# A change to a kernel

A Trainium2 kernel in Tile. Each change is traced through the code before it is run; then its result is given, and at the end why.

## The inputs

From the reference program:

~~~python
D_MODEL = 1024
BATCH = 1
SEQ = 256
DEPTH = 1
CHUNK = 64
CONV_CH = D_MODEL
CONV_K = 31
D_INNER = 2 * D_MODEL
HEAD_DIM = 64
N_HEADS = D_INNER // HEAD_DIM
N_GROUPS = 8
HEADS_PER_GROUP = N_HEADS // N_GROUPS
D_STATE = 128
SSM_CONV_K = 4
XBC_CH = D_INNER + 2 * N_GROUPS * D_STATE
FFN_HIDDEN = ((8 * D_MODEL // 3 + 255) // 256) * 256
RMS_EPS = 1e-6
LN_EPS = 1e-5
OFF_Z = 2 * CONV_CH
OFF_XBC = OFF_Z + D_INNER
OFF_DT = OFF_XBC + XBC_CH
OFF_GATE = OFF_DT + N_HEADS
IN_COLS = OFF_GATE + 2 * D_MODEL
LRU_HEADS = 16
LRU_HEAD_DIM = 64
D_LRU = LRU_HEADS * LRU_HEAD_DIM
SC_GROUPS = 8
SC_GROUP_DIM = 64
D_SC = SC_GROUPS * SC_GROUP_DIM
D_MIX = D_LRU + D_SC
D_IN = 2 * D_LRU + 3 * D_SC
LRU_CONV_WIDTH = 4
SC_CONV_WIDTH = 3
RG_C = 8.0
D_FF = 3 * D_MODEL
FFN_CONV_WIDTH = 3
EPS = 1e-6
_drawn_inputs = setup_inputs
def setup_inputs(seed=0):
    out = dict(first_inputs(seed))
    for name, value in second_inputs(seed + 1).items():
        if name != "x":
            out[name + "_2"] = value
    return out
def setup_inputs(seed=0):
    import zlib
    import numpy as np
    out = dict(_drawn_inputs(seed))
    spreads = {}
    factors = {'gate_b': 8.0,
     'glu_b': 4.783,
     'conv_ln_b': 5.726,
     'conv_pw_b': 3.452,
     'ssm_conv_b': 2.689,
     'norm1_g_2': 5.926,
     'lru_conv_b_2': 27.568,
     'lru_ba_2': 64.0,
     'lru_bx_2': 64.0,
     'norm2_g_2': 46.376,
     'final_g_2': 7.493}
    for name, (base, spread) in spreads.items():
        noise = np.random.default_rng([zlib.crc32(name.encode()), seed]).standard_normal(out[name].shape)
        drawn = base * np.exp(spread * noise) if base else spread * noise
        out[name] = jnp.asarray(drawn.astype(out[name].dtype))
    for name, factor in factors.items():
        out[name] = (out[name] * factor).astype(out[name].dtype)
    return out
~~~

## The kernel

This version passes the check below.

~~~python
from collections import deque
from contextlib import ExitStack, contextmanager
from functools import partial
import concourse.bass as bass
import concourse.tile as tile
from concourse import mybir
from concourse._compat import with_exitstack
F32 = mybir.dt.float32
F32R = mybir.dt.float32r
BF16 = mybir.dt.bfloat16
AF = mybir.ActivationFunctionType
ALU = mybir.AluOpType
PSUM = bass.MemoryType.PSUM
P = 128
T = 256
DM = 1024
FH = 2816
DFF = 3072
RMS_EPS = 1e-6
LN_EPS = 1e-5
OFF_Z, OFF_XBC, OFF_DT, OFF_GATE = 2048, 4096, 8192, 8224
AHEAD = 1
UBUFS = 36
NPROD = 4
LATER = 100.0
RATE = 1.5
DELAY = 4
XLATE = 0.0
SOON = 20.0
TOL = 100.0
TABLE_US = 3.0
COLS = [
    ("mix_pre_g", 8), ("glu_b", 16), ("conv_dw_w", 31 * 8), ("conv_dw_b", 8),
    ("conv_ln_g", 8), ("conv_ln_b", 8), ("conv_pw_b", 8), ("ssm_conv_w", 4 * 32),
    ("ssm_conv_b", 32), ("gate_b", 16), ("d_skip", 16), ("ssm_norm_g", 16),
    ("dt_bias", 1), ("a_log", 1),
    ("lru_conv_w_2", 4 * 8), ("lru_conv_b_2", 8), ("lru_ba_2", 8), ("lru_bx_2", 8),
    ("lru_lambda_2", 8), ("sc_conv_w_2", 3 * 4), ("ffn_conv_w_2", 3 * 48),
]
COFF, _n = {}, 0
for _name, _w in COLS:
    COFF[_name] = _n
    _n += _w
NCOL = _n
K8 = [(0, 4), (4, 4)]
K12 = [(8, 4), (0, 4), (4, 4)]
K22 = [(0, 2)] + [(k, 4) for k in range(2, 22, 4)]
K24 = [(k, 4) for k in range(0, 24, 4)]
K_ID, K_LOW, K_MASK, K_E, K_SEL, K_N = 0, 128, 256, 384, 416, 432
def free_size(ap):
    n = 1
    for d in ap.shape[1:]:
        n *= d
    return n
def cost_ns(eng, method, args, kw):
    out = args[0]
    n = free_size(out)
    if eng == "pe":
        if method == "transpose":
            return 0.8333 * n
        lhs = args[1]
        if lhs.dtype == BF16:
            return 0.4167 * n
        if lhs.dtype == F32R:
            return (0.4167 if n >= 256 else 1.6667) * n
        return (1.6667 if free_size(lhs) > 64 else 0.9) * n
    if eng == "act":
        t = (51 if args[1].space == PSUM else 93) + 0.8333 * n
        t += 93 * sum(isinstance(kw.get(k), bass.AP) for k in ("bias", "scale"))
        return t + (92 if "accum_out" in kw else 0)
    if eng == "dve":
        if method == "scalar_tensor_tensor":
            return (129 if isinstance(args[2], bass.AP) else 67) + 1.042 * n
        if method == "tensor_scalar":
            return (129 if isinstance(args[2], bass.AP) else 67) + 0.52 * n
        if method in ("tensor_copy", "memset"):
            return 67 + 0.52 * n
        return 67 + (6.3 if method == "reciprocal" else 1.042) * n
    return 100 + 0.9 * n
class Op:
    __slots__ = ("i", "eng", "ns", "calls", "prio", "deps", "tiles", "func", "dma", "new")
class Recorder:
    LATENCY = 130.0
    TABLES = {AF.Exp: 1, AF.Sigmoid: 2, AF.Silu: 3, AF.Gelu_apprx_tanh: 4, AF.Sqrt: 5}
    def __init__(self, nc):
        self.nc, self.ops, self.clock, self.offset, self.group = nc, [], 0.0, 0.0, None
        self.seen, self.open = {}, False
        self.tensors = {}
    def engine(self, key, eng):
        return Engine(self, key, eng)
    @contextmanager
    def shift(self, us):
        old, self.offset = self.offset, self.offset + us
        yield
        self.offset = old
    @contextmanager
    def block(self):
        self.open, self.group = True, None
        yield
        self.open, self.group = False, None
    def region(self, ap):
        t = ap.tensor
        row = 1
        for d in t.shape[1:]:
            row *= d
        if ap.space == PSUM:
            return (0, 128, 0, row)
        p, f = divmod(ap.offset, row)
        last = f + sum((n - 1) * s for s, n in ap.ap[1:])
        return (p, p + ap.ap[0][1], f, last + 1)
    def add(self, key, eng, method, args, kw):
        outs = [args[0]] + ([kw["accum_out"]] if "accum_out" in kw else [])
        ins = [x for x in (*args[1:], *(v for k, v in kw.items() if k != "accum_out")) if isinstance(x, bass.AP)]
        dma = method == "dma_start"
        ns = 60.0 if dma else cost_ns(key, method, args, kw)
        if self.open and self.group is not None:
            op = self.group
            op.ns += ns
        else:
            op = Op()
            op.i, op.eng, op.ns, op.calls, op.deps, op.tiles = len(self.ops), key, ns, [], set(), set()
            op.prio = self.clock + self.offset
            op.func = args[2] if key == "act" and not dma else None
            op.dma = 0
            self.ops.append(op)
            self.group = op
        if dma:
            op.dma = 4 * free_size(args[0]) * args[0].shape[0]
        op.calls.append((eng, method, args, kw))
        if key == "pe":
            self.clock += ns / 1000
        for aps, w in ((ins, False), (outs, True)):
            for ap in aps:
                t = ap.tensor
                if not hasattr(t, "tag_meta"):
                    continue
                self.tensors[t.name] = t
                op.tiles.add(t.name)
                r = self.region(ap)
                kept = []
                for o, q, ow in self.seen.setdefault(t.name, []):
                    hit = q[0] < r[1] and r[0] < q[1] and q[2] < r[3] and r[2] < q[3]
                    if hit and (w or ow) and o != op.i:
                        op.deps.add(o)
                    inside = r[0] <= q[0] and q[1] <= r[1] and r[2] <= q[2] and q[3] <= r[3]
                    if not (w and inside):
                        kept.append((o, q, ow))
                if (op.i, r, w) not in kept:
                    kept.append((op.i, r, w))
                self.seen[t.name] = kept
    def schedule(self):
        ops = self.ops
        succ, wait = [[] for _ in ops], [len(o.deps) for o in ops]
        for o in ops:
            for d in o.deps:
                succ[d].append(o.i)
        users, order, slots, where = {}, {}, {}, {}
        for o in ops:
            o.new = []
            for t in sorted(o.tiles):
                if t not in users:
                    tag = self.tensors[t].tag
                    slots.setdefault(tag, [0.0] * self.tensors[t].tag_meta.bufs)
                    where[t] = tag
                    order.setdefault(tag, []).append(t)
                    o.new.append(t)
                users[t] = users.get(t, 0) + 1
        ready, end, start = [0.0] * len(ops), [0.0] * len(ops), [0.0] * len(ops)
        placed, last_use = set(), {}
        free = {}
        able = {}
        for o in ops:
            able.setdefault(o.eng, set())
            free[o.eng] = 0.0
            if not wait[o.i]:
                able[o.eng].add(o.i)
        table, dma_free, left = 0, 0.0, len(ops)
        out = []
        def slot_time(o):
            s = 0.0
            for tag in {where[t] for t in o.new}:
                mine = [t for t in o.new if where[t] == tag]
                earlier = order[tag].index(mine[0])
                if len(slots[tag]) < earlier + len(mine):
                    return None
                s = max(s, sorted(slots[tag])[len(mine) - 1])
            return s
        while left:
            best = None
            for e, ids in able.items():
                cand = []
                for i in ids:
                    o = ops[i]
                    s = max(free[e], ready[i])
                    if best is not None and s > best[0] + TOL:
                        continue
                    if o.new:
                        q = slot_time(o)
                        if q is None:
                            continue
                        s = max(s, q)
                    cand.append((s, i))
                if not cand:
                    continue
                m = min(cand)[0]
                pick = None
                for s, i in cand:
                    if s <= m + TOL:
                        o = ops[i]
                        p = o.prio
                        if e == "act" and o.func in self.TABLES and self.TABLES[o.func] != table:
                            p += TABLE_US
                        if pick is None or (p, i) < pick[:2]:
                            pick = (p, i, s)
                if best is None or pick[2] < best[0]:
                    best = (pick[2], pick[1], e)
            if best is None:
                raise RuntimeError("no instruction can be placed")
            s, i, e = best
            o = ops[i]
            ns = o.ns
            if e == "act":
                f = self.TABLES.get(o.func)
                if f is not None and f != table:
                    table, ns = f, ns + 1283
                elif o.func == AF.Tanh and table in (0, 5):
                    table, ns = 1, ns + 1283
            start[i], free[e] = s, s + ns
            end[i] = s + ns
            if o.dma:
                dma_free = max(dma_free, s + 1500) + o.dma / 360
                end[i] = dma_free + 500
            able[e].discard(i)
            for t in o.new:
                tag = where[t]
                slots[tag].remove(min(slots[tag]))
                order[tag].remove(t)
            for t in o.tiles:
                users[t] -= 1
                last_use[t] = max(last_use.get(t, 0.0), end[i])
                if not users[t]:
                    slots[where[t]].append(last_use[t] + 50)
            for j in succ[i]:
                lat = 0.0 if ops[j].eng == e == "pe" else self.LATENCY
                ready[j] = max(ready[j], end[i] + lat)
                wait[j] -= 1
                if not wait[j]:
                    able[ops[j].eng].add(j)
            out.append(o)
            left -= 1
        self.span = max(end)
        return out
    def issue(self, call):
        eng, method, args, kw = call
        return getattr(eng, method)(*args, **kw)
    def run(self, tc):
        with tc.manual_schedule():
            for o in self.schedule():
                for call in o.calls:
                    self.issue(call)
class Engine:
    def __init__(self, rec, key, eng):
        self.rec, self.key, self.eng = rec, key, eng
    def __getattr__(self, method):
        return partial(self.put, method)
    def put(self, method, *args, **kw):
        self.rec.add(self.key, self.eng, method, args, kw)
@with_exitstack
def block_kernel(ctx: ExitStack, tc: tile.TileContext, a: dict, out: bass.AP):
    nc = tc.nc
    rec = Recorder(nc)
    act, dve, pe = rec.engine("act", nc.scalar), rec.engine("dve", nc.vector), rec.engine("pe", nc.tensor)
    sync, pool = rec.engine("sp", nc.sync), rec.engine("pool", nc.gpsimd)
    cp = ctx.enter_context(tc.tile_pool(name="cp", bufs=1))
    wp = ctx.enter_context(tc.tile_pool(name="wp", bufs=3))
    hp = ctx.enter_context(tc.tile_pool(name="hp", bufs=4))
    bp = ctx.enter_context(tc.tile_pool(name="bp", bufs=7))
    tp = ctx.enter_context(tc.tile_pool(name="tp", bufs=9))
    sp = ctx.enter_context(tc.tile_pool(name="sp", bufs=16))
    up = ctx.enter_context(tc.tile_pool(name="up", bufs=UBUFS))
    pa = ctx.enter_context(tc.tile_pool(name="pa", bufs=4, space=PSUM))
    pm = ctx.enter_context(tc.tile_pool(name="pm", bufs=4, space=PSUM))
    cnt = [0]
    def nm(s):
        cnt[0] += 1
        return f"{s}{cnt[0]}"
    def u(dt=F32, shape=(P, 2, T)):
        return up.tile(list(shape), dt, tag="u", name=nm("u"))
    def big(dt=F32, shape=(P, DM)):
        return bp.tile(list(shape), dt, tag="b", name=nm("b"))
    def row(dt=F32, shape=(64, T)):
        return tp.tile(list(shape), dt, tag="t", name=nm("t"))
    def small(n):
        return sp.tile([P, n], F32, tag="s", name=nm("s"))
    def acc():
        return pa.tile([P, 2, T], F32, tag="acc", name=nm("acc"))
    def misc(shape=(P, 2, T), dt=F32):
        return pm.tile(list(shape), dt, tag="m", name=nm("m"))
    def flat(t):
        return t.rearrange("p a b -> p (a b)")
    units = []
    def cols_unit(w, k0, nk, c0):
        units.append((nk, [(slice(0, 512), w[k0 * P:(k0 + nk) * P, c0:c0 + 512])]))
    def pair_unit(w, k0, nk, c0, c1):
        units.append((nk, [
            (slice(0, 256), w[k0 * P:(k0 + nk) * P, c0:c0 + 256]),
            (slice(256, 512), w[k0 * P:(k0 + nk) * P, c1:c1 + 256]),
        ]))
    w_in, w_in_2 = a["w_in"], a["w_in_2"]
    for g in range(4):
        for k in (0, 4):
            pair_unit(w_in, k, 4, 256 * g, 1024 + 256 * g)
    def w_in_group(c):
        for k in (0, 4):
            cols_unit(w_in, k, 4, c)
    for g in range(4):
        w_in_group(OFF_XBC + 2048 + 512 * g)
    for g in range(4):
        w_in_group(OFF_Z + 512 * g)
        w_in_group(OFF_XBC + 512 * g)
    for g in range(4):
        w_in_group(OFF_GATE + 512 * g)
    for g in range(2):
        for k in (0, 4, 8, 12):
            cols_unit(a["ssm_out_w"], k, 4, 512 * g)
    for g in range(2):
        for k in (0, 4):
            cols_unit(a["conv_pw_w"], k, 4, 512 * g)
    for k in (0, 4):
        for c in range(2):
            cols_unit(a["w_out"], k, 4, 512 * c)
    for g in range(11):
        for k in (0, 4):
            pair_unit(a["w_gate_up"], k, 4, 256 * g, FH + 256 * g)
    for k, n in K22:
        for c in range(2):
            cols_unit(a["w_down"], k, n, 512 * c)
    for c in (1024, 0, 512, 2560, 3072, 2048, 1536):
        for k in (0, 4):
            cols_unit(w_in_2, k, 4, c)
    for k, n in K12:
        for c in range(2):
            cols_unit(a["w_out_2"], k, n, 512 * c)
    for g in range(12):
        for k in (0, 4):
            pair_unit(a["w_up_2"], k, 4, 256 * g, DFF + 256 * g)
    for k, n in K24:
        for c in range(2):
            cols_unit(a["w_down_2"], k, n, 512 * c)
    wt = {}
    issued, taken = [0], [0]
    def ahead(n):
        while issued[0] < min(n, len(units)):
            i = issued[0]
            nk, parts = units[i]
            raw = wp.tile([P, 4, 512], F32, tag="raw", name=f"raw{i}")
            hi = wp.tile([P, 4, 512], F32R, tag="hi", name=f"hi{i}")
            lo = wp.tile([P, 4, 512], F32R, tag="lo", name=f"lo{i}")
            for cs, src in parts:
                sync.dma_start(raw[:, :nk, cs], src.rearrange("(k p) c -> p k c", p=P))
            act.activation(hi[:, :nk], raw[:, :nk], AF.Copy)
            dve.tensor_tensor(lo[:, :nk], raw[:, :nk], hi[:, :nk].bitcast(F32), ALU.subtract)
            wt[i] = (hi, lo, nk)
            issued[0] += 1
    def take():
        i = taken[0]
        taken[0] += 1
        ahead(i + 1 + AHEAD)
        return wt.pop(i)
    steps, credit = deque(), [0.0]
    def hook():
        credit[0] += RATE
        while steps and credit[0] >= 1.0:
            steps.popleft()()
            credit[0] -= 1.0
        credit[0] = min(credit[0], RATE)
    def mm3(ps, lh, ll, rh, rl, start, stop):
        pe.matmul(ps, lh, rh, start=start, stop=False, skip_group_check=True)
        pe.matmul(ps, ll, rh, start=False, stop=False, skip_group_check=True)
        pe.matmul(ps, lh, rl, start=False, stop=stop, skip_group_check=True)
    def a_group(h, nu):
        ps = (acc(), acc())
        for i in range(nu):
            hi, lo, nk = take()
            last = i == nu - 1
            for c in range(4):
                cs = slice(c * P, (c + 1) * P)
                o = ps[c // 2][:, c % 2]
                with rec.block():
                    for k in range(nk):
                        hh, hl = h[4 * i + k]
                        s0 = i == 0 and k == 0 and c % 2 == 0
                        pe.matmul(o, hi[:, k, cs], hh, start=s0, stop=False, skip_group_check=True)
                        pe.matmul(o, hi[:, k, cs], hl, start=False, stop=False, skip_group_check=True)
                with rec.block():
                    for k in range(nk):
                        pe.matmul(o, lo[:, k, cs], h[4 * i + k][0], start=False, stop=last and k == nk - 1, skip_group_check=True)
                hook()
        return ps
    def b_part(o, w, h, k0, t, first, last):
        hi, lo, nk = w
        ts = slice(t * P, (t + 1) * P)
        with rec.block():
            for k in range(nk):
                hh, hl = h[k0 + k]
                pe.matmul(o, hh[:, ts], hi[:, k], start=first and k == 0, stop=False, skip_group_check=True)
                pe.matmul(o, hl[:, ts], hi[:, k], start=False, stop=False, skip_group_check=True)
        with rec.block():
            for k in range(nk):
                pe.matmul(o, h[k0 + k][0][:, ts], lo[:, k], start=False, stop=last and k == nk - 1, skip_group_check=True)
    def b_pair(h):
        w = [take(), take()]
        ps = [flat(acc()) for _ in range(2)]
        for t in range(2):
            for i in range(2):
                b_part(ps[t], w[i], h, 4 * i, t, i == 0, i == 1)
        return ps
    def b_all(h, k_units, done):
        ps = [[flat(acc()) for _ in range(2)] for _ in range(2)]
        for i, (k0, _) in enumerate(k_units[:-1]):
            for c in range(2):
                w = take()
                for t in range(2):
                    b_part(ps[t][c], w, h, k0, t, i == 0, False)
        w = [take(), take()]
        warm = small(1)
        act.activation(warm, w[0][0][:, 0, 0:1].bitcast(F32), AF.Sqrt, scale=0.0)
        for t in range(2):
            for c in range(2):
                b_part(ps[t][c], w[c], h, k_units[-1][0], t, False, True)
            done(t, ps[t])
    def split(src):
        hi, lo = u(F32R), u(F32R)
        act.activation(hi, src, AF.Copy)
        dve.tensor_tensor(lo, src, hi.bitcast(F32), ALU.subtract)
        return [(hi[:, i], lo[:, i]) for i in range(2)]
    def new_h():
        hi = [hp.tile([P, 4, T], F32R, tag="h", name=nm("h")) for _ in range(2)]
        lo = [hp.tile([P, 4, T], F32R, tag="h", name=nm("h")) for _ in range(2)]
        return hi, lo, [(hi[k // 4][:, k % 4], lo[k // 4][:, k % 4]) for k in range(8)]
    xt = [big(), big()]
    kc = cp.tile([P, K_N], F32, name="kc")
    pc = cp.tile([P, NCOL], F32, name="pc")
    for t in range(2):
        sync.dma_start(xt[t], a["x"][t * P:(t + 1) * P, :])
    act.dma_start(kc, a["consts"])
    act.dma_start(pc, a["cols"])
    def col(name, i, rows=P):
        return pc[:rows, COFF[name] + i:COFF[name] + i + 1]
    ident = kc[:, K_ID:K_ID + P]
    low = kc[:, K_LOW:K_LOW + P]
    ones = cp.tile([P, P], F32, name="ones")
    dve.memset(ones, 1.0)
    eps = cp.tile([P, 3], F32, name="eps")
    dve.memset(eps[:, 0:1], RMS_EPS)
    dve.memset(eps[:, 1:2], LN_EPS)
    dve.memset(eps[:, 2:3], 4.0 * RMS_EPS)
    idb = cp.tile([P, P], BF16, name="idb")
    mkb = cp.tile([P, 2, P], BF16, name="mkb")
    er = cp.tile([64, 32], F32R, name="er")
    def rstd_of(ss, n, scale, e=0):
        sd, rs = small(n), small(n)
        act.activation(sd, ss, AF.Sqrt, bias=eps[:, e:e + 1], scale=scale)
        dve.reciprocal(rs, sd)
        return rs
    def sum_sq(dst, src):
        junk = u(F32, (P, 512))
        act.activation(junk, src, AF.Square, accum_out=dst)
    def norm_col(parts, e=0):
        ss, s1 = small(2), small(1)
        for c in range(2):
            sum_sq(ss[:, c:c + 1], parts[c])
        dve.tensor_tensor(s1, ss[:, 0:1], ss[:, 1:2], ALU.add)
        return rstd_of(s1, 1, 1.0 / DM, e)
    def diag(rs):
        d = row(F32, (P, P))
        dve.tensor_scalar(d, ident, rs, None, ALU.mult)
        return d
    def put_t(src, hi, lo, c, t, dg=None):
        ps = misc((P, 4, P))
        ts = slice(t * P, (t + 1) * P)
        for k in range(4):
            x = src[:, k * P:(k + 1) * P]
            if dg is None:
                pe.transpose(ps[:, k], x, ident)
            else:
                pe.matmul(ps[:, k], x, dg, start=True, stop=True, skip_group_check=True)
        act.activation(hi[c][:, :, ts], ps, AF.Copy)
        dve.tensor_tensor(lo[c][:, :, ts], ps, hi[c][:, :, ts].bitcast(F32), ALU.subtract)
    def softplus(dst, v, mk):
        e, rc, z, z2, q, mx = mk(), mk(), mk(), mk(), mk(), mk()
        act.activation(e, v, AF.Abs)
        act.activation(e, e, AF.Exp, scale=-1.0)
        dve.tensor_scalar(rc, e, 2.0, None, ALU.add)
        dve.reciprocal(rc, rc)
        dve.tensor_tensor(z, e, rc, ALU.mult)
        dve.tensor_tensor(z2, z, z, ALU.mult)
        dve.tensor_scalar(q, z2, 1.0 / 15.0, None, ALU.mult)
        for c in (13.0, 11.0, 9.0, 7.0, 5.0, 3.0):
            dve.scalar_tensor_tensor(q, q, 1.0 / c, z2, ALU.add, ALU.mult)
        dve.scalar_tensor_tensor(q, q, 1.0, z, ALU.add, ALU.mult)
        dve.tensor_scalar(mx, v, 0.0, None, ALU.max)
        dve.scalar_tensor_tensor(dst, q, 2.0, mx, ALU.mult, ALU.add)
    def load_row(name):
        r = big()
        sync.dma_start(r, a[name].to_broadcast([P, DM]))
        return r
    ahead(AHEAD)
    hi, lo, h = new_h()
    ss = small(2)
    act.activation(big(), xt[0], AF.Square, accum_out=ss[:, 0:1])
    dve.scalar_tensor_tensor(big(), xt[1], 1.0, xt[1], ALU.mult, ALU.mult, accum_out=ss[:, 1:2])
    rs = rstd_of(ss, 2, 1.0 / DM)
    dg = [diag(rs[:, t:t + 1]) for t in range(2)]
    for c2 in range(4):
        ps = misc()
        for c in range(2):
            for t in range(2):
                pe.matmul(ps[:, c, t * P:(t + 1) * P], xt[t][:, (2 * c2 + c) * P:(2 * c2 + c + 1) * P], dg[t],
                          start=True, stop=True, skip_group_check=True)
        for c in range(2):
            k = 2 * c2 + c
            g = col("mix_pre_g", k)
            act.activation(h[k][0], ps[:, c], AF.Identity, scale=g)
            dve.scalar_tensor_tensor(h[k][1], ps[:, c], g, h[k][0].bitcast(F32), ALU.mult, ALU.subtract)
    dve.tensor_copy(idb, ident)
    for r in range(2):
        dve.tensor_copy(mkb[:, r], kc[:, K_MASK:K_MASK + P])
    act.activation(er, kc[:64, K_E:K_E + 32], AF.Copy)
    wd, wdh, wdl = big(F32, (P, 8, P)), big(F32R, (P, 8, P)), big(F32R, (P, 8, P))
    pool.memset(wd, 0.0)
    for r in range(2):
        sync.dma_start(wd[:, :, 32 * r:32 * r + 32], w_in[:, OFF_DT:OFF_DT + 32].rearrange("(k p) c -> p k c", p=P))
    act.activation(wdh, wd, AF.Copy)
    dve.tensor_tensor(wdl, wd, wdh.bitcast(F32), ALU.subtract)
    ps = misc()
    for k in range(8):
        mm3(ps[:, 0], wdh[:, k], wdl[:, k], h[k][0], h[k][1], k == 0, k == 7)
    dv, dt, adt, acs = row(), row(), row(), row()
    act.activation(dv, ps[:64, 0], AF.Identity, bias=col("dt_bias", 0, 64))
    softplus(dt, dv, row)
    an = small(1)
    act.activation(an[:64], col("a_log", 0, 64), AF.Exp)
    dve.tensor_scalar(adt, dt, an[:64], -1.0, ALU.mult, ALU.mult)
    for c in range(2):
        cs = slice(c * P, (c + 1) * P)
        dve.tensor_tensor_scan(acs[:, cs], ones[:64], adt[:, cs], 0.0, ALU.mult, ALU.add)
    ah = row(F32R)
    act.activation(ah, acs, AF.Copy)
    st = cp.tile([64, 3, P], F32R, name="st")
    for seg, c in ((0, 1), (1, 0), (2, 1)):
        cs = slice(c * P, (c + 1) * P)
        dve.tensor_copy(st[:32, seg], ah[:32, cs].bitcast(F32))
        dve.tensor_tensor(st[32:64, seg], acs[32:64, cs], ah[32:64, cs].bitcast(F32), ALU.subtract)
    ps = misc((P, 6, 32))
    for i, (src, c) in enumerate(((dt, 0), (dt, 1), (acs, 1), (acs, 0), (adt, 0))):
        pe.transpose(ps[:, i], src[:32, c * P:(c + 1) * P], ident[:32, :32])
    tok = cp.tile([P, 5, 32], F32, name="tok")
    dve.tensor_copy(tok, ps[:, :5])
    bias = cp.tile([P, 3, 32], F32, name="bias")
    dve.tensor_scalar(bias[:, 0:2], tok[:, 2:4], -1.0, None, ALU.mult)
    ps = misc((P, 1, 32))
    pe.matmul(ps[:, 0], low, tok[:, 4], start=True, stop=True)
    dve.tensor_copy(bias[:, 2], ps[:, 0])
    cv, v = [], []
    def tap(k, ct):
        y, x = cv[ct // 2][:, ct % 2], v[ct // 2][:, ct % 2]
        w = col("conv_dw_w", 31 * ct + k)
        if k == 30:
            act.activation(y, x, AF.Identity, scale=w, bias=col("conv_dw_b", ct))
        else:
            s = 30 - k
            dve.scalar_tensor_tensor(y[:, s:], x[:, :T - s], w, y[:, s:], ALU.mult, ALU.add)
    def tap2(k, i):
        s = 30 - k
        pr = u()
        for c in range(2):
            act.activation(pr[:, c, s:], v[i][:, c, :T - s], AF.Copy, scale=col("conv_dw_w", 31 * (2 * i + c) + k))
        dve.tensor_tensor(cv[i][:, :, s:], cv[i][:, :, s:], pr[:, :, s:], ALU.add)
    def conv_taps(i):
        cv.append(u())
        for k in range(30, -1, -1):
            if k < 30 and (k * NPROD) // 30 != ((k + 1) * NPROD) // 30:
                tap2(k, i)
            else:
                tap(k, 2 * i)
                tap(k, 2 * i + 1)
    for g in range(4):
        pv, pg = a_group(h, 2)
        sg, vt = u(), u()
        for c in range(2):
            act.activation(sg[:, c], pg[:, c], AF.Sigmoid, bias=col("glu_b", 8 + 2 * g + c))
        for c in range(2):
            dve.scalar_tensor_tensor(vt[:, c], pv[:, c], col("glu_b", 2 * g + c), sg[:, c], ALU.add, ALU.mult)
        v.append(vt)
        with rec.shift(LATER):
            conv_taps(g)
    xbc = {}
    def xbc_group(g):
        for b, ps in enumerate(a_group(h, 2)):
            y = u()
            for c in range(2):
                ct = 4 * g + 2 * b + c
                w = [col("ssm_conv_w", 4 * ct + k) for k in range(4)]
                act.activation(y[:, c], ps[:, c], AF.Identity, scale=w[3], bias=col("ssm_conv_b", ct))
            for k in (2, 1, 0):
                for c in range(2):
                    s = 3 - k
                    dve.scalar_tensor_tensor(y[:, c, s:], ps[:, c, :T - s], col("ssm_conv_w", 4 * (4 * g + 2 * b + c) + k),
                                             y[:, c, s:], ALU.mult, ALU.add)
            o = u()
            with rec.shift(XLATE):
                act.activation(o, y, AF.Silu)
            xbc[2 * g + b] = o
    live = {}
    def ssd_prep(g):
        xs = xbc[g]
        bt, ct = xbc[8 + g // 2][:, g % 2], xbc[12 + g // 2][:, g % 2]
        pg = misc((P, 512))
        pe.matmul(pg[:, 0:128], bt[:, P:], ct[:, P:], start=True, stop=True, skip_group_check=True)
        pe.matmul(pg[:, 128:384], bt[:, :P], ct, start=True, stop=True, skip_group_check=True)
        gs = u(F32, (P, 512))
        act.activation(gs[:, :384], pg[:, :384], AF.Copy)
        px = misc()
        for c in range(2):
            for s in range(2):
                pe.transpose(px[:, s, c * P:(c + 1) * P], xs[:, c, s * P:(s + 1) * P], ident)
        xd = u()
        for s in range(2):
            for r in range(4):
                hs = slice(64 * r, 64 * r + 64)
                act.activation(xd[:, s, hs], px[:, s, hs], AF.Copy, scale=tok[:, s, 4 * g + r:4 * g + r + 1])
        live[g] = (gs, xd)
    def ssd_a(g, r):
        hd = 4 * g + r
        pd = misc((P, 512))
        pe.matmul(pd[:, :384], er[:, hd:hd + 1].to_broadcast([64, P]), flat(st), start=True, stop=False, skip_group_check=True)
        pe.matmul(pd[:, :256], idb, flat(mkb), start=False, stop=True, skip_group_check=True)
        d = u(F32, (P, 512))
        for i in range(3):
            ss = slice(i * P, (i + 1) * P)
            act.activation(d[:, ss], pd[:, ss], AF.Exp, bias=bias[:, i, hd:hd + 1])
        dve.tensor_tensor(d[:, :384], d[:, :384], live[g][0][:, :384], ALU.mult)
        live[g, r] = d
    def ssd_b(g, r):
        if r == 0:
            live[g, "y"] = misc()
        py, xd, m = live[g, "y"], live[g][1], live.pop((g, r))
        o = py[64 * (r % 2):64 * (r % 2) + 64, r // 2]
        hs = slice(64 * r, 64 * r + 64)
        pe.matmul(o, xd[:, 0, hs], m[:, 128:384], start=True, stop=False, skip_group_check=True)
        pe.matmul(o[:, P:], xd[:, 1, hs], m[:, 0:128], start=False, stop=True, skip_group_check=True)
    def ssd_end(g):
        xs, py = xbc[g], live.pop((g, "y"))
        live.pop(g)
        for c in range(2):
            dve.scalar_tensor_tensor(xs[:, c], xs[:, c], col("d_skip", 2 * g + c), py[:, c], ALU.mult, ALU.add)
        dve.tensor_tensor(xs, xs, zt[g], ALU.mult)
    def ssd_steps(g):
        a, b = [partial(ssd_a, g, r) for r in range(4)], [partial(ssd_b, g, r) for r in range(4)]
        return [partial(ssd_prep, g), a[0], a[1], b[0], a[2], b[1], a[3], b[2], b[3], partial(ssd_end, g)]
    hy = [None] * 16
    def ssd_norm(g0):
        ps = misc()
        for g in range(g0, g0 + 4):
            sq = u()
            act.activation(sq, xbc[g], AF.Square)
            for c in range(2):
                pe.matmul(ps[:4, 0], kc[:, K_SEL + 4 * (g - g0):K_SEL + 4 * (g - g0) + 4], sq[:, c],
                          start=g == g0 and c == 0, stop=g == g0 + 3 and c == 1)
        sd, rs = row(F32, (4, T)), row(F32, (4, T))
        act.activation(sd, ps[:4, 0], AF.Sqrt, bias=eps[:4, 0:1], scale=1.0 / 256)
        dve.reciprocal(rs, sd)
        live["rs", g0] = rs
    def ssd_scale(g):
        pb = misc()
        pe.matmul(pb[:, 0], ident[:4, g % 4:g % 4 + 1].to_broadcast([4, P]), live["rs", g // 4 * 4], start=True, stop=True)
        for c in range(2):
            dve.scalar_tensor_tensor(xbc[g][:, c], xbc[g][:, c], col("ssm_norm_g", 2 * g + c), pb[:, 0], ALU.mult, ALU.mult)
        hy[2 * g:2 * g + 2] = split(xbc[g])
    gt = []
    half_b = small(16)
    dve.tensor_scalar(half_b, pc[:, COFF["gate_b"]:COFF["gate_b"] + 16], 0.5, None, ALU.mult)
    def gate_group(g):
        for b, ps in enumerate(a_group(h, 2)):
            o = u()
            for c in range(2):
                act.activation(o[:, c], ps[:, c], AF.Tanh, scale=0.5, bias=half_b[:, 4 * g + 2 * b + c:4 * g + 2 * b + c + 1])
            if g < 2:
                act.activation(o, o, AF.Identity, bias=ones[:, 0:1])
            gt.append(o)
    zt = []
    def z_group(g):
        for ps in a_group(h, 2):
            z = u()
            act.activation(z, ps, AF.Silu)
            zt.append(z)
    for g in range(4, 8):
        xbc_group(g)
    for g in range(4):
        z_group(g)
        xbc_group(g)
        steps.extend([lambda: None] * DELAY + ssd_steps(2 * g) + ssd_steps(2 * g + 1))
        if g % 2 == 1:
            steps.append(partial(ssd_norm, 2 * g - 2))
            steps.extend(partial(ssd_scale, i) for i in range(2 * g - 2, 2 * g + 2))
    for g in range(4):
        gate_group(g)
    while steps:
        steps.popleft()()
    ps = misc()
    for ct in range(8):
        pe.matmul(ps[:, 0], ones, cv[ct // 2][:, ct % 2], start=ct == 0, stop=ct == 7)
    mu = row(F32, (P, T))
    act.activation(mu, ps[:, 0], AF.Copy, scale=1.0 / DM)
    ps = misc()
    for i in range(4):
        dve.tensor_tensor(cv[i], cv[i], mu.unsqueeze(1).to_broadcast([P, 2, T]), ALU.subtract)
        sq = u()
        act.activation(sq, cv[i], AF.Square)
        for c in range(2):
            pe.matmul(ps[:, 0], ones, sq[:, c], start=i == 0 and c == 0, stop=i == 3 and c == 1)
    sd, rs = row(F32, (P, T)), row(F32, (P, T))
    act.activation(sd, ps[:, 0], AF.Sqrt, bias=eps[:, 1:2], scale=1.0 / DM)
    dve.reciprocal(rs, sd)
    hc = []
    for i in range(4):
        dve.tensor_tensor(cv[i], cv[i], rs.unsqueeze(1).to_broadcast([P, 2, T]), ALU.mult)
        for c in range(2):
            act.activation(cv[i][:, c], cv[i][:, c], AF.Silu, scale=col("conv_ln_g", 2 * i + c), bias=col("conv_ln_b", 2 * i + c))
        hc.extend(split(cv[i]))
    for g in range(2):
        for b, ps in enumerate(a_group(hy, 4)):
            o = gt[4 + 2 * g + b]
            dve.scalar_tensor_tensor(o, o, 1.0, ps, ALU.add, ALU.mult)
    hm = []
    for g in range(2):
        for b, ps in enumerate(a_group(hc, 2)):
            i = 2 * g + b
            o = gt[i]
            for c in range(2):
                dve.scalar_tensor_tensor(o[:, c], ps[:, c], col("conv_pw_b", 2 * i + c), o[:, c], ALU.add, ALU.mult)
            dve.tensor_tensor(o, o, gt[4 + i], ALU.add)
            hm.extend(split(o))
    def load_rows(*names):
        return [load_row(n) for n in names]
    def mixed_in(post, pre, x, e=0):
        pg, g = load_rows(post, pre)
        xg = [big(), big()]
        for t in range(2):
            dve.tensor_tensor(xg[t], x[t], g, ALU.mult)
        dve.tensor_tensor(g, pg, g, ALU.mult)
        hi, lo, h = new_h()
        rn = [None, None]
        def done(t, ps):
            with rec.shift(-SOON):
                rs = norm_col(ps, e)
                for c in range(2):
                    cs = slice(512 * c, 512 * c + 512)
                    y = u(F32, (P, 512))
                    dve.scalar_tensor_tensor(y, ps[c], rs, g[:, cs], ALU.mult, ALU.mult)
                    dve.tensor_tensor(xg[t][:, cs], xg[t][:, cs], y, ALU.add)
                    put_t(xg[t][:, cs], hi, lo, c, t)
            for c in range(2):
                cs = slice(512 * c, 512 * c + 512)
                y = u(F32, (P, 512))
                dve.scalar_tensor_tensor(y, ps[c], rs, pg[:, cs], ALU.mult, ALU.mult)
                dve.tensor_tensor(x[t][:, cs], x[t][:, cs], y, ALU.add)
            rn[t] = norm_col([x[t][:, :512], x[t][:, 512:]])
        return done, h, rn
    done, h, rn = mixed_in("mix_post_g", "ffn_pre_g", xt, 2)
    b_all(hm, K8, done)
    f = []
    for g in range(11):
        ps = b_pair(h)
        sg = u()
        for t in range(2):
            act.activation(sg[:, t], ps[t][:, :T], AF.Silu, scale=rn[t])
            dve.scalar_tensor_tensor(sg[:, t], ps[t][:, T:], rn[t], sg[:, t], ALU.mult, ALU.mult)
        pf = misc()
        for c in range(2):
            for t in range(2):
                pe.transpose(pf[:, c, t * P:(t + 1) * P], sg[:, t, c * P:(c + 1) * P], ident)
        f.extend(split(pf))
    c8, lam = small(8), small(8)
    dve.tensor_scalar(lam, pc[:, COFF["lru_lambda_2"]:COFF["lru_lambda_2"] + 8], -1.0, None, ALU.mult)
    softplus(c8, lam, lambda: small(8))
    dve.tensor_scalar(c8, c8, -8.0, None, ALU.mult)
    done, h, rn = mixed_in("ffn_post_g", "norm1_g_2", xt)
    b_all(f, K22, done)
    bd = []
    for w in range(2):
        for i in range(2):
            t_ = u(F32, (P, 4, P))
            sync.dma_start(t_, a["lru_w"][w, 4 * i:4 * i + 4].rearrange("k p c -> p k c"))
            bd.append(t_)
    def gate_half():
        ps = b_pair(h)
        o = [u(F32, (P, 512)) for _ in range(2)]
        for t in range(2):
            act.activation(o[t], ps[t], AF.Gelu_apprx_tanh, scale=rn[t])
        return o
    gg = [gate_half()]
    rb = row(F32, (P, T))
    ps = misc()
    for t in range(2):
        pe.matmul(ps[:, 0, t * P:(t + 1) * P], ones, diag(rn[t]), start=True, stop=True, skip_group_check=True)
    dve.tensor_copy(rb, ps[:, 0])
    rb2 = row(F32, (P, T))
    dve.tensor_tensor(rb2, rb, rb, ALU.mult)
    def both(r):
        return r.unsqueeze(1).to_broadcast([P, 2, T])
    xl = []
    for g in range(2):
        for b, ps in enumerate(a_group(h, 2)):
            z, y = u(), u()
            dve.tensor_tensor(z, ps, both(rb), ALU.mult)
            for c in range(2):
                ct = 4 * g + 2 * b + c
                act.activation(y[:, c], z[:, c], AF.Identity, scale=col("lru_conv_w_2", 4 * ct + 3), bias=col("lru_conv_b_2", ct))
            for k in (2, 1, 0):
                for c in range(2):
                    s = 3 - k
                    dve.scalar_tensor_tensor(y[:, c, s:], z[:, c, :T - s], col("lru_conv_w_2", 4 * (4 * g + 2 * b + c) + k),
                                             y[:, c, s:], ALU.mult, ALU.add)
            xl.append(y)
    la, ea, hx = [None] * 4, [None] * 4, []
    def lru_gates(i):
        pr, pi = misc(), misc()
        for c in range(2):
            ct = 2 * i + c
            pe.matmul(pr[:, c], bd[ct // 4][:, ct % 4], xl[i][:, c], start=True, stop=True, skip_group_check=True)
            pe.matmul(pi[:, c], bd[2 + ct // 4][:, ct % 4], xl[i][:, c], start=True, stop=True, skip_group_check=True)
        r, ig = u(), u()
        for c in range(2):
            act.activation(r[:, c], pr[:, c], AF.Sigmoid, bias=col("lru_ba_2", 2 * i + c))
            act.activation(ig[:, c], pi[:, c], AF.Sigmoid, bias=col("lru_bx_2", 2 * i + c))
        dve.tensor_tensor(xl[i], xl[i], ig, ALU.mult)
        dve.tensor_tensor(r, r, c8[:, 2 * i:2 * i + 2].unsqueeze(2).to_broadcast([P, 2, T]), ALU.mult)
        la[i] = r
    def lru_decay(i):
        e, a2 = u(), u()
        act.activation(e, la[i], AF.Exp)
        act.activation(la[i], la[i], AF.Tanh)
        act.activation(a2, e, AF.Square)
        dve.scalar_tensor_tensor(la[i], a2, 1.0, la[i], ALU.add, ALU.mult)
        ea[i] = e
    def lru_input(i):
        act.activation(la[i], la[i], AF.Sqrt, scale=-1.0)
        dve.tensor_tensor(xl[i], xl[i], la[i], ALU.mult)
        for c in range(2):
            dve.tensor_tensor_scan(la[i][:, c], ea[i][:, c], xl[i][:, c], 0.0, ALU.mult, ALU.add)
    def lru_out(i):
        pg = misc()
        for c in range(2):
            k = (2 * i + c) % 4
            for t in range(2):
                pe.transpose(pg[:, c, t * P:(t + 1) * P], gg[i // 2][t][:, k * P:(k + 1) * P], ident)
        dve.tensor_tensor(la[i], la[i], pg, ALU.mult)
        hx.extend(split(la[i]))
    for i in range(4):
        steps.append(partial(lru_gates, i))
    for i in range(4):
        steps.append(partial(lru_decay, i))
    for i in range(4):
        steps.append(partial(lru_input, i))
    cc = []
    for ps in a_group(h, 2):
        o = u()
        dve.tensor_tensor(o, ps, both(rb2), ALU.mult)
        cc.append(o)
    cy = []
    for b, ps in enumerate(a_group(h, 2)):
        dve.tensor_tensor(cc[b], ps, cc[b], ALU.mult)
        y = u()
        for c in range(2):
            ct = 2 * b + c
            act.activation(y[:, c], cc[b][:, c], AF.Identity, scale=col("sc_conv_w_2", 3 * ct + 2))
            for k in (1, 0):
                s = 2 - k
                dve.scalar_tensor_tensor(y[:, c, s:], cc[b][:, c, :T - s], col("sc_conv_w_2", 3 * ct + k), y[:, c, s:], ALU.mult, ALU.add)
        cy.append(y)
    hs = []
    for b, ps in enumerate(a_group(h, 2)):
        dve.tensor_tensor(cy[b], ps, cy[b], ALU.mult)
        dve.tensor_tensor(cy[b], cy[b], both(rb), ALU.mult)
        hs.extend(split(cy[b]))
    gg.append(gate_half())
    while steps:
        steps.popleft()()
    for i in range(4):
        lru_out(i)
    hx = hx + hs
    hi, lo, h = new_h()
    gr, = load_rows("norm2_g_2")
    def done2(t, ps):
        with rec.shift(-SOON):
            xg = big()
            for c in range(2):
                cs = slice(512 * c, 512 * c + 512)
                dve.tensor_tensor(xt[t][:, cs], ps[c], xt[t][:, cs], ALU.add)
            rs = norm_col([xt[t][:, :512], xt[t][:, 512:]])
            for c in range(2):
                cs = slice(512 * c, 512 * c + 512)
                dve.tensor_tensor(xg[:, cs], xt[t][:, cs], gr[:, cs], ALU.mult)
            d = diag(rs)
            for c in range(2):
                put_t(xg[:, 512 * c:512 * c + 512], hi, lo, c, t, d)
    b_all(hx, K12, done2)
    f = []
    for g in range(12):
        if g == 0:
            ps, pt = b_pair(h), [misc(), misc()]
            for t in range(2):
                y = u(F32, (P, 512))
                act.activation(y, ps[t], AF.Copy)
                for b in range(2):
                    for c in range(2):
                        pe.transpose(pt[b][:, c, t * P:(t + 1) * P], y[:, (2 * b + c) * P:(2 * b + c + 1) * P], ident)
            ps = pt
        else:
            ps = a_group(h, 2)
        ys = []
        for b in range(2):
            y = u()
            for c in range(2):
                act.activation(y[:, c], ps[b][:, c], AF.Identity, scale=col("ffn_conv_w_2", 3 * (24 * b + 2 * g + c) + 2))
            for k in (1, 0):
                for c in range(2):
                    s = 2 - k
                    dve.scalar_tensor_tensor(y[:, c, s:], ps[b][:, c, :T - s], col("ffn_conv_w_2", 3 * (24 * b + 2 * g + c) + k),
                                             y[:, c, s:], ALU.mult, ALU.add)
            ys.append(y)
        act.activation(ys[0], ys[0], AF.Gelu_apprx_tanh)
        dve.tensor_tensor(ys[0], ys[0], ys[1], ALU.mult)
        f.extend(split(ys[0]))
    gr, = load_rows("final_g_2")
    def done3(t, ps):
        y = big()
        with rec.shift(-SOON):
            for c in range(2):
                cs = slice(512 * c, 512 * c + 512)
                dve.tensor_tensor(xt[t][:, cs], ps[c], xt[t][:, cs], ALU.add)
            rs = norm_col([xt[t][:, :512], xt[t][:, 512:]])
            for c in range(2):
                cs = slice(512 * c, 512 * c + 512)
                dve.tensor_tensor(y[:, cs], xt[t][:, cs], gr[:, cs], ALU.mult)
            act.activation(y[:, :512], y[:, :512], AF.Copy, scale=rs)
            act.dma_start(out[t * P:(t + 1) * P, :512], y[:, :512])
            dve.tensor_scalar(y[:, 512:], y[:, 512:], rs, None, ALU.mult)
            sync.dma_start(out[t * P:(t + 1) * P, 512:], y[:, 512:])
    b_all(f, K24, done3)
    rec.run(tc)
_BIG = ["w_in", "conv_pw_w", "ssm_out_w", "w_out", "w_gate_up", "w_down", "w_in_2", "w_out_2", "w_up_2", "w_down_2"]
_ROWS = ["mix_post_g", "ffn_pre_g", "ffn_post_g", "norm1_g_2", "norm2_g_2", "final_g_2"]
_TAPS = {"conv_dw_w": 31, "ssm_conv_w": 4, "lru_conv_w_2": 4, "sc_conv_w_2": 3, "ffn_conv_w_2": 3}
def kernel(**inputs):
    import numpy as _np
    import concourse.bacc as _bacc
    import concourse.tile as _tile
    from concourse import mybir as _mybir
    from concourse.bass_utils import run_bass_kernel_spmd as _run
    ins = {k: _np.asarray(v) for k, v in inputs.items()}
    arrays = {"x": ins["x"].reshape(T, DM)}
    for n in _BIG:
        arrays[n] = ins[n][0]
    for n in _ROWS:
        arrays[n] = ins[n].reshape(1, DM)
    cols = _np.zeros((P, NCOL), _np.float32)
    for n, w in COLS:
        v = ins[n].reshape(ins[n].shape[1:])
        o = COFF[n]
        if n in _TAPS:
            k = _TAPS[n]
            cols[:, o:o + w] = v.reshape(k, w // k, P).transpose(2, 1, 0).reshape(P, w)
        elif n in ("dt_bias", "a_log"):
            cols[:32, o] = v
            cols[32:64, o] = v
        elif n == "d_skip":
            cols[:, o:o + w] = _np.repeat(v, 64).reshape(w, P).T
        else:
            cols[:, o:o + w] = v.reshape(w, P).T
    arrays["cols"] = cols
    lru = _np.zeros((2, 8, P, P), _np.float32)
    for i, n in enumerate(("lru_wa_2", "lru_wx_2")):
        w = ins[n][0]
        for b in range(8):
            lru[i, b, :64, :64] = w[2 * b]
            lru[i, b, 64:, 64:] = w[2 * b + 1]
    arrays["lru_w"] = lru
    i = _np.arange(P)
    k = _np.zeros((P, K_N), _np.float32)
    k[:, K_ID:K_ID + P] = i[:, None] == i[None, :]
    k[:, K_LOW:K_LOW + P] = i[:, None] > i[None, :]
    k[:, K_MASK:K_MASK + P] = _np.where(i[:, None] > i[None, :], -1e30, 0.0)
    k[:, K_E:K_E + 32] = (i[:, None] % 32) == _np.arange(32)[None, :]
    for g in range(4):
        k[:, K_SEL + 5 * g] = 1.0
    arrays["consts"] = k
    nc = _bacc.Bacc("TRN2", target_bir_lowering=False, num_devices=1)
    aps, feed = {}, {}
    for n, v in arrays.items():
        v = _np.ascontiguousarray(v)
        feed[f"in_{n}"] = v
        aps[n] = nc.dram_tensor(f"in_{n}", v.shape, _mybir.dt.from_np(v.dtype), kind="ExternalInput").ap()
    o = nc.dram_tensor("out_0", (T, DM), F32, kind="ExternalOutput").ap()
    with _tile.TileContext(nc) as tc:
        block_kernel(tc, aps, o)
    r = _run(nc, [feed], core_ids=[0])
    return r.results[0]["out_0"].reshape(1, T, DM)
~~~

## The check

Each version is built for the chip and then run in the instruction-level simulator with its race detector on. The run must end, and the outputs must be finite and agree with the reference within bounds. A version can fail by a data race, a semaphore race, a deadlock, NaN or inf, wrong values, a read of memory that it has not written, or a refusal by the build. The simulator fills memory that was never written with NaN and refuses most reads of bytes that still belong to an earlier tile. Tile gives a tile its slot at its first write; tiles of one tag take their slots in the order in which the code first writes them, while other ready work may be reordered; a deadlock over slots is found when the kernel is built.

## Change 1, to the kernel above

~~~diff
--- before.py
+++ after.py
@@ -20,7 +20,7 @@
 LN_EPS = 1e-5
 OFF_Z, OFF_XBC, OFF_DT, OFF_GATE = 2048, 4096, 8192, 8224
 AHEAD = 1
-UBUFS = 36
+UBUFS = 30
 NPROD = 4
 LATER = 100.0
 RATE = 1.5
@@ -573,12 +573,12 @@
             dve.scalar_tensor_tensor(y[:, s:], x[:, :T - s], w, y[:, s:], ALU.mult, ALU.add)
     def tap2(k, i):
         s = 30 - k
-        pr = u()
+        pr = up.tile([P, 2, T], F32, tag="pr", bufs=2, name=nm("pr"))
         for c in range(2):
             act.activation(pr[:, c, s:], v[i][:, c, :T - s], AF.Copy, scale=col("conv_dw_w", 31 * (2 * i + c) + k))
         dve.tensor_tensor(cv[i][:, :, s:], cv[i][:, :, s:], pr[:, :, s:], ALU.add)
     def conv_taps(i):
-        cv.append(u())
+        cv.append(up.tile([P, 2, T], F32, tag="cv", bufs=4, name=nm("cv")))
         for k in range(30, -1, -1):
             if k < 30 and (k * NPROD) // 30 != ((k + 1) * NPROD) // 30:
                 tap2(k, i)
~~~

### Trace

1. The diff, hunk by hunk.
- Hunk 1: `UBUFS` 36 → 30, the slot count of tag "u" in pool `up` (2 KiB per partition per slot: 2×256×4 B).
- Hunk 2, `tap2`: `pr` moves from tag "u" to a new tag "pr", `bufs=2`, shape [128, 2, 256] F32.
- Hunk 2, `conv_taps`: `cv[i]` moves to a new tag "cv", `bufs=4`, same shape. No PSUM bank, index or engine changes.

2. Space. Before: 36 × 2 KiB = 72 KiB. After: (30 + 2 + 4) × 2 KiB = 72 KiB. The total is unchanged, so SBUF is not the issue.

3. Tag "cv". Four tiles, four slots, no waiting. First write is `tap(30, ...)`, an `act.activation` over the full `y` for both halves, before any accumulate. Closed.

4. Tag "pr". With NPROD = 4, `tap2` runs at k = 29, 22, 14, 7. Each `pr` is written on `[:, c, s:]` and read on `[:, :, s:]`, the same bytes. Its reader needs only `cv[i]` and earlier taps on `v[i]`, none of which needs a new "u" slot. Two slots rotate freely, and `v[0..3]` are always released eventually.

5. How slots are modelled. `slot_time` returns None when `len(slots[tag]) < earlier + len(mine)`, and `schedule` raises "no instruction can be placed" when nothing is placeable. A tile may be placed early only if a free slot remains for every earlier unallocated tile of its tag. So the model sticks only if the program-order count of live "u" tiles exceeds 30. A tile is live from first touch to last touch in recorded order. The question is that peak.

6. Hook timing. Each `a_group(h, 2)` calls `hook` 8 times. With steps queued, the credit runs 1.5 → 1 step, 2.0 → 2 steps, so 12 steps per group. Queue pushes: 24 after g=0, 29 after g=1, 24 after g=2, 29 after g=3. During g=1, 24 run. During g=2, 24 of 29 run (ssd 2, 3), leaving norm(0) and four scales. During g=3, those 5, 4 delays, ssd(4) and half of ssd(5) run.

7. Live count at the end of g=3. B and C tiles `xbc[8..15]`: 8 and 12 go after prep(1), 9 and 13 after prep(3), 10 and 14 after prep(5); 11 and 15 stay = 2. `hy` for 0..3 = 8 tiles, `xbc[0..3]` freed. `xbc[4..7]` = 4. `zt[5..7]` = 3. ssd(5) holds gs, xd, d = 3 to 4. Total about 21.

8. Gate groups. Queue: 5 + 29 = 34 steps, 12 per group, each group then adds 2 `gt` tiles. Gate 0: rest of ssd(5), delays, prep(6), a0, a1. Gate 1: rest of ssd(6) (7), five of ssd(7). Gate 2: five of ssd(7), norm(4), scales 4..7. At that point `gt` = 4, and `hy` grows to 16 while `xbc[4..7]` go. At the last split: 4 + 14 + 2 + 1 = 21. After gate 3: `hy` 16 + `gt` 8 = 24.

9. Layer norm section. `sq` adds one transient: 25. Then `hc.extend(split(cv[i]))` for i = 0..3 allocates 2 "u" tiles each: 26, 28, 30, 32. In the passing version `cv` also sat in "u": 24 + 4 = 28, rising to 24 + 8 + 1 = 33 at most, inside 36. Now freeing `cv[i]` returns nothing to "u", and 32 exceeds 30 in program order.

10. Can reordering escape? `hy` is released by `a_group(hy, 4)`, which comes later in the code but allocates no "u" tile: it uses `acc()`, the raw/hi/lo weight tags and `gt[4..7]` in place. Its weight slots are freed by the gate groups and by its own earlier units. But every `hy` tile is read by both g=0 and g=1 groups. Both can run without `hc`: the first group's PSUM drains by `dve.scalar_tensor_tensor(o, o, 1.0, ps, ...)`, which needs no new slot, and `pa` has 4 slots. During g=1, unit i frees `hy[4i..4i+3]`. So the stalled `split(cv[3])` is skipped by `slot_time` until `hy` tiles free, and the emitted order places it later. This corrects step 5: an excess in program order sticks only if release depends on the blocked tile, and here it does not. Tile still sees "u" first writes, in the emitted order, with a free slot each time.

11. Remaining peaks. First FFN: `f` = 22 tiles, plus `sg`, then `y` and `junk` in `done` as `f` drains: within 30. LRU: `bd` 4, `gg` 4, `xl` 4, `la` 4, `ea` 4, `cc`/`cy` 4, `hs` 4; staged, with `bd` gone after the gates, it stays under 30. Second FFN: 22 + `ys[0]` 1 + split 2 = 25, then 24 + transients.

12. Weighing. No data path changes, and dependencies come from Tile. The riskiest point is the slot demand of 32 at `split(cv[3])`, closed by `if q is None: continue` together with `a_group(hy, 4)` needing no "u" tile. The recorder reads `tag_meta.bufs` per tag, so the new tags are modelled. The forecast is a pass, with a slot deadlock the residual risk.

Verdict before the run: it passes the check (chance of passing: 80 in 100).

### Result

The version deadlocked.

~~~text
DeadlockException: Deadlock detected!
Tile pr44_144 (needed by I-1563, InstActivation from kernel.py::255) is waiting for a slot of tag 'pr' of pool 'up' (bufs=2); all of that tag's slots are held by pr42_142, pr43_143.
Tile raw9_193 (needed by I-1624, InstDMACopy from kernel.py::255) is waiting for a slot of tag 'raw' of pool 'wp' (bufs=3); all of that tag's slots are held by raw6_165, raw7_177, raw8_180.
If the tiles on a line above must be live at the same time, raise bufs= for their tag or give some of them another tag.
  line 1007, in kernel: with _tile.TileContext(nc) as tc:
~~~

## Trying a fix

At I-1563 an activation must first-write `pr44_144`, while `pr42_142` and `pr43_143` hold both "pr" slots; `raw9_193` is the second waiter, its three slots held by `raw6_165` to `raw8_180`. By the name counter, pr41 to pr44 are the four `tap2` tiles of conv group 0. `tap2` fills each in two activations, and only the earlier recorded one carries the tile in `o.new`. The c=1 half has no dependency on it, so `schedule` can emit it with no slot check. The activation queue then stops there, likely ahead of a weight copy that the vector queue needs before `pr42_142` can be read. `bufs=2` exposed this. Whichever access is placed first must claim the slot; doing that in `schedule` also covers half-written "u", "cv" and "raw" tiles.

~~~diff
--- before.py
+++ after.py
@@ -164,5 +164,5 @@
                     where[t] = tag
                     order.setdefault(tag, []).append(t)
-                    o.new.append(t)
+                o.new.append(t)
                 users[t] = users.get(t, 0) + 1
         ready, end, start = [0.0] * len(ops), [0.0] * len(ops), [0.0] * len(ops)
@@ -195,4 +195,5 @@
                     if best is not None and s > best[0] + TOL:
                         continue
+                    o.new = [t for t in o.new if t not in placed]
                     if o.new:
                         q = slot_time(o)
@@ -236,4 +237,5 @@
                 slots[tag].remove(min(slots[tag]))
                 order[tag].remove(t)
+                placed.add(t)
             for t in o.tiles:
                 users[t] -= 1
~~~

Every op now lists its tiles until `placed` holds them, so neither half of a `pr` tile can be emitted before a slot is free in the model. The reader of `pr42_142` or `pr43_143` therefore precedes the first write of `pr44_144`. Space and slot counts stay as they were. The risk is a changed order that meets "no instruction can be placed" with 30 "u" slots, notably around `split(cv[3])`; the `hy` tiles can still drain there, so a pass is likely. Chance of passing: 82 in 100.

The patched version passed the check.

The pass supports the slot-accounting cause; the queue order behind the stall stays likely, and the patched version was not run on a chip. The patch cures the fault for the check and keeps all of change 1. It gives up the uncounted early writes, because an op that first touches a tile now waits for a slot in the model. The three hunks ran together, so none is proven alone. The two loads of a paired `raw` tile did not have this gap: `region` gives them overlapping ranges, so the second already depended on the first.

## Why change 1 failed

Tile gives a tile its slot at its first write, so a scheduler that fixes the order can deadlock on a tag with few slots if it does not test for a slot at whichever write it places first. Here `run` fixes each engine's order with `tc.manual_schedule()`, so one early write holds up all work behind it on its engine. Before the change, spare slots among the 36 shared "u" slots may have absorbed such writes; no run shows it.

On a chip. The build stops while the instructions are being ordered, so no program exists and nothing reaches a chip.

The trace in hindsight. Step 4 went wrong: "Two slots rotate freely". It checked only the data dependencies of the reader and assumed that the recorder reserves a slot before any write to `pr`. Step 5 read `slot_time` but not its guard `if o.new:`. Setting that guard beside the `for c in range(2)` loop of `tap2` shows the gap.

Step 10's "with a free slot each time" fails for the same reason. Step 12's "the new tags are modelled" holds for the slot counts but not for the first writes.

Step 6 miscounts. An empty queue leaves the credit at 1.5, so the next hook runs 3 steps. g=2 therefore runs 25 of 29 and leaves four scales, and step 8's queue is 33, not 34.

The demand of 32 against 30 in step 9 is not the reported fault: the patched version passes with `UBUFS` at 30 and the `split(cv[i])` calls unchanged.

To carry over. When a tile moves to a tag with few slots in a kernel that orders its own instructions, check whether every op that can write the tile first is subject to the scheduler's slot test. Independent writes to disjoint parts of one tile are the place to look.
